# A change to a kernel

A Trainium2 kernel in Tile. Each change is traced through the code before it is run; then its result is given, and at the end why.

## The inputs

From the reference program:

~~~python
D_MODEL = 1024
BATCH = 1
SEQ = 2048
DEPTH = 1
GRID_W = 64
CTX_LEN = 256
D_MIX = D_MODEL
D_S5 = D_MIX // 2
S5_GROUP = 16
S5_GROUPS = D_S5 // S5_GROUP
S5_STATE = 64
D_LRU = D_MIX - D_S5
LRU_HEADS = 8
LRU_HEAD_DIM = D_LRU // LRU_HEADS
CONV_W = 4
CONV_LEFT = CONV_W // 2
LRU_C = 8.0
D_IN = D_S5 + 2 * D_LRU
D_FF = -(-(8 * D_MODEL) // (3 * 256)) * 256
N_DIR = 2
EPS = 1e-6
kernel_name = "hybrid_s5_rglru_dit_block"
_drawn_inputs = setup_inputs
def setup_inputs(seed: int = 0) -> dict:
    key = jax.random.key(seed)
    ks = jax.random.split(key, 32)
    f32 = jnp.float32
    def nrm(k, shape, scale):
        return scale * jax.random.normal(k, shape, f32)
    L, G, N, P = DEPTH, S5_GROUPS, S5_STATE, S5_GROUP
    n_idx = jnp.arange(N, dtype=f32)
    a_pow_c = jax.random.uniform(ks[24], (L, N_DIR, D_LRU), f32, 0.9, 0.999)
    a0 = a_pow_c ** (1.0 / LRU_C)
    return {
        "x": nrm(ks[0], (BATCH, SEQ, D_MODEL), 1.0),
        "c": nrm(ks[1], (BATCH, D_MODEL), 1.0),
        "ctx": nrm(ks[2], (BATCH, CTX_LEN, D_MODEL), 1.0),
        "c_ctx": nrm(ks[3], (D_MODEL,), 1.0),
        "w_ada": nrm(ks[4], (L, D_MODEL, 6 * D_MODEL), D_MODEL ** -0.5),
        "b_ada": nrm(ks[5], (L, 6 * D_MODEL), 0.02),
        "norm_gains": 1.0 + nrm(ks[6], (L, 4, D_MODEL), 0.05),
        "w_in": nrm(ks[7], (L, D_MODEL, D_IN), D_MODEL ** -0.5),
        "s5_a_re": -0.5 + nrm(ks[8], (L, N_DIR, G, N), 0.01),
        "s5_a_im": math.pi * n_idx + nrm(ks[9], (L, N_DIR, G, N), 0.01),
        "s5_log_dt": jax.random.uniform(ks[10], (L, N_DIR, G), f32, math.log(1e-3), math.log(1e-1)),
        "s5_b_re": nrm(ks[11], (L, N_DIR, G, N, P), (2 * P) ** -0.5),
        "s5_b_im": nrm(ks[12], (L, N_DIR, G, N, P), (2 * P) ** -0.5),
        "s5_c_re": nrm(ks[13], (L, N_DIR, G, P, N), (2 * N) ** -0.5),
        "s5_c_im": nrm(ks[14], (L, N_DIR, G, P, N), (2 * N) ** -0.5),
        "s5_d": nrm(ks[15], (L, D_S5), 1.0),
        "s5_w_glu": nrm(ks[16], (L, D_S5, D_S5), D_S5 ** -0.5),
        "s5_b_glu": nrm(ks[17], (L, D_S5), 0.01),
        "lru_conv_w": nrm(ks[18], (L, CONV_W, D_LRU), CONV_W ** -0.5),
        "lru_conv_b": nrm(ks[19], (L, D_LRU), 0.01),
        "lru_w_rg": nrm(ks[20], (L, N_DIR, LRU_HEADS, LRU_HEAD_DIM, LRU_HEAD_DIM), LRU_HEAD_DIM ** -0.5),
        "lru_b_rg": nrm(ks[21], (L, N_DIR, D_LRU), 0.01),
        "lru_w_ig": nrm(ks[22], (L, N_DIR, LRU_HEADS, LRU_HEAD_DIM, LRU_HEAD_DIM), LRU_HEAD_DIM ** -0.5),
        "lru_b_ig": nrm(ks[23], (L, N_DIR, D_LRU), 0.01),
        "lru_lambda": jnp.log(a0) - jnp.log1p(-a0),
        "w_out": nrm(ks[25], (L, D_MIX, D_MODEL), D_MIX ** -0.5),
        "w_ffn_in": nrm(ks[26], (L, D_MODEL, 2 * D_FF), D_MODEL ** -0.5),
        "w_ffn_out": nrm(ks[27], (L, D_FF, D_MODEL), D_FF ** -0.5),
    }
def setup_inputs(seed=0):
    import zlib
    import numpy as np
    out = dict(_drawn_inputs(seed))
    spreads = {}
    factors = {'ctx': 116.838,
     's5_a_re': 64.0,
     's5_a_im': 61.112,
     's5_log_dt': 64.0,
     's5_b_re': 64.0,
     's5_b_im': 64.0,
     's5_c_re': 64.0,
     's5_c_im': 64.0,
     's5_w_glu': 2.784,
     's5_b_glu': 200.0,
     'lru_conv_b': 5.479,
     'lru_b_rg': 64.0,
     'lru_b_ig': 42.917}
    for name, (base, spread) in spreads.items():
        noise = np.random.default_rng([zlib.crc32(name.encode()), seed]).standard_normal(out[name].shape)
        drawn = base * np.exp(spread * noise) if base else spread * noise
        out[name] = jnp.asarray(drawn.astype(out[name].dtype))
    for name, factor in factors.items():
        out[name] = (out[name] * factor).astype(out[name].dtype)
    return out
~~~

## The kernel

This version passes the check below. Parts that the changes do not touch are left out, as marked.

~~~python
import math
from contextlib import ExitStack
from itertools import cycle
import concourse.bass as bass
import concourse.tile as tile
from concourse import mybir
from concourse.masks import make_identity
F32 = mybir.dt.float32
F32R = mybir.dt.float32r
I32 = mybir.dt.int32
AF = mybir.ActivationFunctionType
ALU = mybir.AluOpType
MUL, ADD, SUB = ALU.mult, ALU.add, ALU.subtract
PSUM = bass.MemoryType.PSUM
DRAM = bass.MemoryType.DRAM
D = 1024
KT = 8
SEQ = 2048
CTX = 256
# ... lines 20 to 24 left out
NJ = SEQ // T
NC_ = CTX // T
NPOS = NJ + NC_
NCOL = NJ + 2 * NC_
NPAIR = 16
EPS = 1e-6
MAGIC = 1.5 * 2.0 ** 23
TWO_PI = 2.0 * math.pi
C_C, C_BADA, C_G = 0, 16, 64
C_BGLU, C_CW, C_CB, C_BRG, C_BIG, C_LAM = 0, 4, 20, 24, 32, 40
XC = 2 + CTX + 3 + SEQ + 1
XO = XC - 3
LAT = CTX + 3
class Hybrid:
    def __init__(self, ctx, tc, A, out):
        self.ctx, self.tc, self.nc, self.A, self.out = ctx, tc, tc.nc, A, out
    def pool(self, es, name, bufs, side="left", **kw):
        kw["side"] = side
        return es.enter_context(self.tc.tile_pool(name=name, bufs=bufs, reuse_waits="tile", **kw))
# ... lines 44 to 55 left out
        mm(ps, wh, xh, start=first, stop=False)
        mm(ps, wh, xl, start=False, stop=False)
        mm(ps, wl, xh, start=False, stop=last)
    def square(self, junk, x, ss):
        self.nc.scalar.activation(junk, x, AF.Square, scale=D ** -0.5, accum_out=ss)
    def rstd(self, pool, out, ss, n, tag):
        nc, v = self.nc, self.nc.vector
        t = pool.tile([128, n], F32, name=f"rs_t{tag}")
        nc.scalar.activation(t, ss, AF.Sqrt, bias=self.eps)
# ... lines 65 to 84 left out
    def run(self):
        nc, tc, ctx = self.nc, self.tc, self.ctx
        self.cp = cp = self.pool(ctx, "const", 1)
        self.dr = ctx.enter_context(tc.tile_pool(name="dram", bufs=1, space=DRAM))
# ... lines 89 to 94 left out
        self.colsA = cp.tile([128, 96], F32, name="colsA")
# ... lines 96 to 98 left out
        self.A2 = cp.tile([128, KT], F32, name="A2")
        self.B2 = cp.tile([128, KT], F32, name="B2")
        self.g1 = cp.tile([128, D], F32, name="g1")
        self.g2 = cp.tile([128, D], F32, name="g2")
# ... lines 103 to 105 left out
        tl = lambda nm, n, sh: [d.tile(sh, F32, name=f"{nm}{i}") for i in range(n)]
# ... lines 107 to 116 left out
        self.OSD = tl("OSD", 16, [128, D])
        self.X1D = tl("X1D", 16, [128, D])
        self.VD = [[d.tile([128, 4, 512], F32, name=f"V{h}{nm}") for nm in self.OPS] for h in range(2)]
        self.AD = {nm: [d.tile([128, SEQ // 2], F32, name=f"{nm}_{f}") for f in range(NFF // 2)] for nm in self.PRODUCTS}
# ... lines 121 to 130 left out
    ENDS = (range(6), range(6, 8))
    def front(self):
        self.ies, self.ues = ExitStack(), ExitStack()
# ... lines 134 to 139 stand in the diff
            nc = self.nc
            with self.tc.manual_schedule(engines={nc.tensor.engine, nc.scalar.engine, nc.vector.engine}):
                vec = self.vectors(ves)
# ... lines 143 to 147 left out
                for _ in range(3):
                    next(prep)
                for _ in vec:
                    pass
                next(self.u)
                ves.close()
                next(self.u)
            for _ in self.u:
                next(prep, None)
            self.rest = self.rest_pass(self.ies)
            for _ in prep:
                next(self.rest)
    def mix(self):
        def run(gen, fill):
            owed = 0.0
            for want in gen:
# ... lines 164 to 170 stand in the diff
            self.ies.close()
        with ExitStack() as es:
            fill = first()
            for _ in range(self.AHEAD):
                next(fill)
            with self.tc.manual_schedule(engines={self.nc.tensor.engine}):
                run(self.s5_main(es), fill)
                for _ in fill:
                    pass
            next(lru)
        self.mm = (lru, aes, bes)
    def mix2(self):
        lru, aes, bes = self.mm
        self.fes = ExitStack()
        fill = {}
        nc = self.nc
        with self.tc.manual_schedule(engines={nc.tensor.engine, nc.scalar.engine, nc.vector.engine}):
            for kind, n in lru:
                if not fill:
                    fill = self.lru_fill(self.fes)
                for _ in range(n):
                    next(fill[kind], None)
            for f in fill.values():
                for _ in f:
                    pass
# ... lines 196 to 203 stand in the diff
        nc, A = self.nc, self.A
        p = self.pool(es, "vec", 1, side="right")
        wp = self.pool(es, "vecw", 5, side="right")
        ps = self.pool(es, "vecps", 1, space=PSUM)
# ... lines 208 to 210 left out
        nc.sync.dma_start(ra[16:64, :], A["b_ada"][0].rearrange("(k p) -> k p", p=128))
        nc.sync.dma_start(ra[64:96, :], A["norm_gains"][0].rearrange("i (k p) -> (i k) p", p=128))
        lent = [self.ht(i) for i in (7, 10, 0, 1, 2, 3, 11)] + [self.wx(i) for i in range(4)]
        ada = [q.bitcast(F32).rearrange("p a f -> p (a f)") for q in lent]
        ada += [wp.tile([128, D], F32, name="wada") for _ in range(16 - len(ada))]
        for i, w in enumerate(ada):
            k, h = divmod(i, 2)
            nc.sync.dma_start(w, A["w_ada"][0, k * 128:(k + 1) * 128, h * D:(h + 1) * D])
# ... lines 219 to 231 left out
        pa = ps.tile([128, 512], F32, name="vr0")
        nc.tensor.transpose(pa[:, :96], ra, self.ident[:96, :96])
        nc.vector.tensor_copy(self.colsA, pa[:, :96])
        nc.scalar.activation(self.cs.rearrange("p k c -> p c k"),
                             self.colsA[:, 0:16].rearrange("p (c k) -> p c k", c=2), AF.Silu)
        nc.scalar.activation(cz[:, :, 0:2], self.cs, AF.Copy)
        pb = ps.tile([128, 512], F32, name="vrb")
        vr = ps.tile([128, 512], F32, name="vr")
# ... lines 240 to 244 left out
        nc.tensor.transpose(pb[:, :48], rb, self.ident[:48, :48])
        nc.vector.tensor_copy(self.colsB, pb[:, :48])
        rows = p.tile([128, 512], F32, name="vrow")
        nc.vector.tensor_copy(rows, vr)
        acc = ps.tile([128, 512], F32, name="vr0")
        for j in range(4):
            nc.tensor.transpose(acc[:, j * 128:(j + 1) * 128], rows[:, j * 128:(j + 1) * 128], self.ident)
        av = acc.rearrange("p (j h i x) -> p h i j x", j=4, h=2, i=2)[:, :, :, :, 0:2]
        b1 = p.tile([128, 8], F32, name="b1")
        nc.vector.tensor_scalar(b1, self.colsA[:, C_BADA + 8:C_BADA + 16], 1.0, None, op0=ADD)
        bc = lambda ap: ap.rearrange("p (i j) -> p i j", i=2).unsqueeze(3).to_broadcast([128, 2, 4, 2])
        b1v, a1v = (q.rearrange("p (i j) c -> p i j c", i=2) for q in (self.B1, self.A1))
        nc.vector.tensor_tensor(b1v, av[:, 0], bc(self.colsA[:, C_BADA:C_BADA + 8]), op=ADD)
        nc.vector.tensor_tensor(a1v, av[:, 1], bc(b1), op=ADD)
        nc.vector.tensor_tensor(a1v, a1v, bc(self.colsA[:, C_G:C_G + 8]), op=MUL)
    def load_w_in(self, col0, pool, stage, place=None, late=False):
        ws = []
        src = self.A["w_in"][0].rearrange("(k p) f -> p k f", p=128)
        for m in range(len(place or range(4))):
            c0 = col0 + m * 128
            if place:
                wh, wl = (t.rearrange("p a (b f) -> p (a b) f", f=128) for t in place[m])
            else:
                wh, wl = (pool.tile([128, KT, 128], F32R, name=f"win{nm}{m}") for nm in "hl")
            raw = stage()
            self.nc.sync.dma_start(raw, src[:, :, c0:c0 + 128])
            if late:
                ws.append((wh, wl, raw))
                continue
            self.split(wh, wl, raw)
            ws.append((wh, wl))
        return ws
    HT = 12
    def ht(self, i):
        return self.htp.tile([128, 2, 512], F32R, name=f"ht{i % self.HT}")
# ... lines 280 to 296 left out
    def u_pass(self, es):
        nc, A = self.nc, self.A
        sp = self.pool(es, "us", 2)
        whole = lambda i: self.ht(i).bitcast(F32).rearrange("p a f -> p (a f)")
        def load(n):
# ... lines 302 to 307 left out
            tiles = []
# ... lines 309 to 324 left out
        def turn(n, tiles, hts, ks):
            cond = 1 if n == 0 else 0
            ntok = 128 * len(tiles)
            for k in ks:
# ... lines 329 to 331 left out
                ht = self.ht(8 * n + k)
# ... lines 333 to 343 left out
        def product(n, m, hts, after):
            ntok = 512 if n else CTX
            pu = psu.tile([128, 512], F32, name="pu")
            wh, wl = ws[m]
# ... lines 348 to 365 left out
        xs = load(0)
# ... lines 367 to 381 left out
        nxt = load(1)
# ... lines 383 to 389 left out
        raw = lambda: xp.tile([128, D], F32, name="xt").rearrange("p (k f) -> p k f", k=KT)
        for n in range(1, 5):
            nxt, nh = None, []
            if n < 4:
                nxt = load(n + 1)
# ... lines 395 to 409 left out
    def exp(self, p, x, tag, want_em1, n=(128, 32)):
# ... lines 411 to 413 left out
        xc, k, r, q, s = t("x"), t("k"), t("r"), t("q"), t("s")
# ... lines 415 to 435 left out
    def s5_prep(self, es):
        nc, A, v = self.nc, self.A, self.nc.vector
        p = self.pool(es, "s5p", 1, side="right")
        st = self.pool(es, "s5st", 2, side="right")
        ps = self.pool(es, "s5pps", 2, side="right", space=PSUM)
# ... lines 441 to 467 left out
        for c, nm in enumerate(("s5_b_re", "s5_b_im")):
# ... lines 469 to 474 left out
        for c, nm in enumerate(("s5_c_re", "s5_c_im")):
# ... lines 476 to 480 left out
        dt, _ = self.exp(p, ld, "d", False)
# ... lines 482 to 487 left out
        p1, p2 = 6.28125, 8115.0 * 2.0 ** -22
        p3 = TWO_PI - p1 - p2
# ... lines 490 to 651 left out
    def s5_tables(self, p, st, fh, fl):
# ... lines 653 to 657 left out
        for k in range(NPAIR):
# ... lines 659 to 669 left out
            nc.scalar.activation(f, f, AF.Sin, scale=-math.pi, bias=hpi)
            v.scalar_tensor_tensor(tb[:, :, 1, :], w, 2.0, f, op0=MUL, op1=MUL)
            nc.scalar.activation(w, w, AF.Square)
            nc.scalar.activation(tb[:, :, 0, :], w, AF.Identity, scale=-2.0, bias=1.0)
            nc.sync.dma_start(self.TAB[k], tb)
            yield
    def s5_main(self, es):
# ... lines 677 to 679 left out
        psv = self.pool(es, "s5psv", 2, side="right", space=PSUM)
        self.psy = psy = self.pool(es, "s5psy", 1, side="right", space=PSUM)
        mm = nc.tensor.matmul
        def load(k):
            r0 = (k % 4) * 32
            u = p.tile([128, 2, NCOL], F32, name="u", bufs=3)
# ... lines 686 to 690 left out
            pc = p.tile([128, 512], F32, name="pc", bufs=3)
            nc.sync.dma_start(pc, self.PKC[k // 4][k % 4])
            md = p.tile([128, 256], F32, name="md", bufs=3)
# ... lines 694 to 697 left out
        def states(k, d, data):
            pe, tb, u = data[:3]
            c0 = 0 if d == 0 else NC_
            pv = psv.tile([128, 2, 512], F32, name="pv")
            for c in range(2):
                for g in range(2):
                    h = slice(g * 64, (g + 1) * 64)
                    mm(pv[h, c, :NPOS], pe[:, d, c, h], u[:, g, c0:c0 + NPOS], start=True, stop=True)
            vv = pv[:, :, :NPOS] if d == 0 else pv[:, :, NPOS - 1::-1]
            cb = tb[:, d, 0, :].unsqueeze(1).to_broadcast([128, 2, NPOS])
            sb = tb[:, d, 1, :].unsqueeze(1).to_broadcast([128, 2, NPOS])
# ... lines 709 to 714 left out
            rho = self.rho[:, d * 16 + k:d * 16 + k + 1].to_broadcast([128, NPOS])
# ... lines 716 to 718 left out
            cb = tb[:, d, 0, NC_ - 1:NPOS - 1].unsqueeze(1).to_broadcast([128, 2, NJ])
            sb = tb[:, d, 1, NC_ - 1:NPOS - 1].unsqueeze(1).to_broadcast([128, 2, NJ])
            xa, xb = z.tile([128, 2, NJ], F32, name="xa"), z.tile([128, 2, NJ], F32, name="xb")
            sf = p.tile([128, 2, NJ], F32, name=f"sf{d}")
            v.tensor_tensor(xa, zs, cb, op=MUL)
# ... lines 724 to 730 stand in the diff
            yt = p.tile([128, 2, NJ], F32, name="yt")
            py = [psy.tile([128, 512], F32, name=f"py{g}")[:, :NJ] for g in range(2)]
            for g in range(2):
# ... lines 734 to 747 left out
        for k in range(NPAIR):
            sts = [states(k, 0, data)]
            nxt = load(k + 1) if k + 1 < NPAIR else None
            yield self.S5_FILL
            sts.append(states(k, 1, data))
# ... lines 753 to 755 left out
            data = nxt
# ... lines 757 to 759 left out
    def rest_pass(self, es):
        nc = self.nc
        st = self.pool(es, "ist", 2)
        ps = self.pool(es, "ips", 2, space=PSUM)
        MORE = 4
        places = cycle([lambda i=i: self.wx(i) for i in range(MORE)] + [lambda i=i: self.ht(i) for i in range(32, 40)])
        def fetch(n, k):
            ntok = 512 if n else CTX
            ht = next(places)()
            y = st.tile([128, 512], F32, name="hty", bufs=4)
            nc.sync.dma_start(y[:, :ntok], self.HD[n][k][:, :ntok])
            self.split(ht[:, 0, :ntok], ht[:, 1, :ntok], y[:, :ntok])
            return ht
        hts = self.hts
        for n, after in ((4, 0), (0, 1), (1, 2), (2, 3), (3, None)):
            ntok = 512 if n else CTX
            nxt = []
            def more(upto):
                if after is not None:
                    nxt.extend(fetch(after, k) for k in range(len(nxt), upto))
            for i in range(6 if n else 2):
                more(min(MORE, i + 1 if n else 2 * i + 2))
                pu = ps.tile([128, 512], F32, name="pu")
                wh, wl = self.wrest[i]
                for k in range(KT):
                    self.mm3(pu[:, :ntok], wh[:, k, :], wl[:, k, :], hts[k][:, 0, :ntok], hts[k][:, 1, :ntok],
                             k == 0, k == KT - 1)
                self.end_rest(n, i + 2, pu, st.tile([128, 512], F32, name="iev"))
                yield 5.4 if n else 2.8
            more(KT)
# ... lines 790 to 798 stand in the diff
        lam = cB[:, C_LAM:C_LAM + 8]
        z, w, s2, q, ccol, ncol = sm("lz"), sm("lw"), sm("ls2"), sm("lq"), sm("lc"), sm("lnc")
        v.tensor_scalar(z, lam, -1.0, None, op0=MUL)
        v.tensor_tensor(z, z, lam, op=ALU.min)
        w, _ = self.exp(p, z, "l", False, (128, 8))
# ... lines 804 to 812 left out
        v.tensor_tensor(q, q, w, op=MUL)
        v.tensor_scalar(z, lam, -1.0, 0.0, op0=MUL, op1=ALU.max)
        v.tensor_tensor(q, q, z, op=ADD)
# ... lines 816 to 828 stand in the diff
                    hs = slice(h * 64, (h + 1) * 64)
# ... lines 830 to 861 stand in the diff
        def scans(d, r, i_, t):
            v.tensor_tensor(i_, i_, t, op=MUL)
            if d == 0:
                scan(t[:, 0:CTX], r[:, 0:CTX], i_[:, 0:CTX], 0.0)
                scan(t[:, LAT:XO], r[:, LAT:XO], i_[:, LAT:XO], t[:, CTX - 1:CTX])
            else:
                scan(t[:, CTX - 1::-1], r[:, CTX - 1::-1], i_[:, CTX - 1::-1], 0.0)
                scan(t[:, XO - 1:LAT - 1:-1], r[:, XO - 1:LAT - 1:-1], i_[:, XO - 1:LAT - 1:-1], t[:, 0:1])
        rows = lambda q, t0, n: q[:, LAT:XO].rearrange("p (c t r) -> p c t r", c=8, t=T)[:, :, t0:t0 + n]
        def gated(m, y, gg, t0=0, n=T):
            cs = slice(t0 * SEQ // T, (t0 + n) * SEQ // T)
# ... lines 873 to 910 stand in the diff
                yield "o", 1
                if m == 3:
                    yield "a", 1
                for h in halves:
                    s = pb.tile([128, H], F32, name="lsq", bufs=2)
                    sq = s[:, :h.stop - h.start]
                    nc.scalar.activation(sq, r[:, h], AF.Square)
                    v.scalar_tensor_tensor(ts[d][:, h], sq, 1.0, ts[d][:, h], op0=ADD, op1=MUL)
                yield "o", 1
                if m == 3:
# ... lines 921 to 941 stand in the diff
                gg = ri[1][1][:, :SEQ]
                nc.sync.dma_start(gg, self.GGD[m])
            y = xc if m < 3 else ts[0]
            if m < 3:
# ... lines 946 to 959 stand in the diff
        return raw
    def split_w_out(self, pool, raws):
        ws = []
        for k, raw in enumerate(raws):
            wh, wl = pool.tile([128, D], F32R, name=f"woh{k}"), pool.tile([128, D], F32R, name=f"wol{k}")
            self.split(wh, wl, raw)
            ws.append((wh, wl))
        return ws
    def mm3r(self, ps, xh, xl, wh, wl, first, last):
        mm = self.nc.tensor.matmul
        mm(ps, xh, wh, start=first, stop=False)
        mm(ps, xh, wl, start=False, stop=False)
        mm(ps, xl, wh, start=False, stop=last)
    def lru_fill(self, es):
        nc, A, v = self.nc, self.A, self.nc.vector
        p = self.pool(es, "gw", 1, side="right")
        st = self.pool(es, "gst", 2, side="right")
        ps = self.pool(es, "gps", 4, side="right", space=PSUM)
        wg = p.tile([128, 4, 512], F32, name="wg")
        nc.sync.dma_start(wg, A["s5_w_glu"][0].rearrange("(k p) f -> p k f", p=128))
        W = 256
        self.evict = lambda: None
        def unit(end):
            self.evict()
            self.evict = end
        def load_g(n):
            y = st.tile([128, 4, W], F32, name="gy", bufs=3)
            nc.sync.dma_start(y, self.YD[:, :, n])
            return y
        def load_o(i):
# ... lines 990 to 996 stand in the diff
                if n < 6:
                    gy.append(load_g(n + 2))
                z = st.tile([128, 4, W], F32, name="gz")
                for m0 in (0, 2):
                    pg = ps.tile([128, 2, W], F32, name="pgl")
                    for m in (m0, m0 + 1):
                        for k in range(4):
                            nc.tensor.matmul(pg[:, m - m0], wg[:, k, m * 128:(m + 1) * 128], gy[n][:, k],
                                             start=k == 0, stop=k == 3)
                    def end(n=n, m0=m0, pg=pg, z=z):
                        for m in (m0, m0 + 1):
                            nc.scalar.activation(z[:, m], pg[:, m - m0], AF.Sigmoid,
                                                 bias=self.colsB[:, C_BGLU + m:C_BGLU + m + 1])
# ... lines 1010 to 1022 stand in the diff
                    po = ps.tile([128, 512], F32, name="pgl")
                    for k in range(4):
                        nc.tensor.matmul(po, ys[i][:, k], wo[k][:, cs], start=k == 0, stop=k == 3)
                    def end(i=i, h=h, o=o, po=po, cs=cs):
                        nc.scalar.activation(o[:, cs], po, AF.Copy)
                        if h:
                            nc.scalar.dma_start(self.OSD[i], o)
# ... lines 1030 to 1051 stand in the diff
            yield
            end = None
            for i in range(3):
                pa = ps.tile([128, 512], F32, name="pgl")
                for k in range(0, KT, 2):
# ... lines 1057 to 1060 left out
                    load()
                    load()
                    if end:
# ... lines 1064 to 1072 stand in the diff
                            nc.tensor.matmul(pr, sel[:, h, :], acc, start=True, stop=True)
                            nc.scalar.activation(self.g1[:, h * 512:(h + 1) * 512], pr, AF.Copy)
                        return
                    pr = ps.tile([128, 512], F32, name="pgl")
                    for m in range(8):
                        nc.tensor.matmul(pr[:, 2 * m:2 * m + 1], acc[:, m % 4 * 128:(m % 4 + 1) * 128],
                                         sel[:, m // 4, 0:1], start=True, stop=True)
                    pv = pr[:, 0:16].rearrange("p (m t) -> p m t", t=2)[:, :, 0]
# ... lines 1081 to 1091 stand in the diff
        nc, A = self.nc, self.A
        for k in range(KT):
            w = tile()
            nc.sync.dma_start(w, A["w_ada"][0, k * 128:(k + 1) * 128, i * D:(i + 1) * D])
            c = self.cs[:, k, 0:1]
            if k == 0:
                nc.gpsimd.tensor_scalar(acc, w, c, 0.0, op0=MUL, op1=ADD)
            else:
                nc.gpsimd.tensor_scalar(w, w, c, 0.0, op0=MUL, op1=ADD)
                nc.gpsimd.tensor_tensor(acc, acc, w, op=ADD)
            yield
    def ada_row(self, g, i, gi, rows, bank):
        nc = self.nc
        gain, bias = rows(), rows()
        nc.sync.dma_start(gain, self.A["norm_gains"][0, gi:gi + 1, :].to_broadcast([128, D]))
        nc.sync.dma_start(bias, self.A["b_ada"][:, i * D:(i + 1) * D].to_broadcast([128, D]))
        for h in range(2):
# ... lines 1109 to 1111 left out
            nc.vector.tensor_tensor(g[:, cs], bias[:, cs], pa, op=ADD)
            nc.vector.tensor_tensor(g[:, cs], gain[:, cs], g[:, cs], op=MUL)
    OPS = ("B11", "T1", "T2", "B21", "T3", "B22", "T4")
    def ffn(self):
        nc, A, v = self.nc, self.A, self.nc.vector
        xsrc = A["x"][0].rearrange("(b p t) d -> b p t d", b=2, t=T)
        with ExitStack() as es:
# ... lines 1119 to 1121 left out
            xes, oes, yes, fes = (ExitStack() for _ in range(4))
# ... lines 1123 to 1126 left out
            pst = self.pool(es, "fpst", 2, space=PSUM)
            pso = self.pool(oes, "fpso", 3, space=PSUM)
            wo = self.wo
            def tile_out(it):
                o = ow.tile([128, D], F32, name="oy", bufs=3)
# ... lines 1132 to 1137 left out
                xt = xp.tile([128, D], F32, name="fx1", bufs=3)
                nc.sync.dma_start(xt, xsrc[it % 2, :, it // 2, :])
                for h in range(2):
                    cs = slice(h * 512, (h + 1) * 512)
                    po = pso.tile([128, 512], F32, name=f"fpg{h}")
                    for k in range(4):
                        self.mm3r(po, yh[:, k], yl[:, k], wo[k][0][:, cs], wo[k][1][:, cs], k == 0, k == 3)
                    v.tensor_tensor(o[:, cs], po, o[:, cs], op=ADD)
                return it, xt, o
            junk = xp.tile([128, D], mybir.dt.bfloat16, name="fjunk")
            def residual(it, xt, o):
# ... lines 1149 to 1151 left out
                v.scalar_tensor_tensor(o, o, rs, self.g1, op0=MUL, op1=MUL)
# ... lines 1153 to 1155 left out
            def norm(xt):
# ... lines 1157 to 1159 left out
                xn = xp.tile([128, D], F32, name="xn", bufs=6)
                nc.scalar.activation(xn, xt, AF.Copy, scale=rs)
                return xn
            def turned(xns, q, y, vec=False):
# ... lines 1164 to 1166 left out
                if vec:
                    v.tensor_scalar(y, tp, self.A2[:, q:q + 1], self.B2[:, q:q + 1], op0=MUL, op1=ADD)
                else:
                    nc.scalar.activation(y, tp, AF.Identity, scale=self.A2[:, q:q + 1], bias=self.B2[:, q:q + 1])
                return y
            def turn(n, xns, ks):
                V = dict(zip(self.OPS, self.VD[n // 2]))
                for k in ks:
                    fy = lambda nm, p=xp: p.tile([128, 512], F32, name=nm, bufs=2)
                    if n == 0:
                        b11, b21 = (turned(xns, q, first[:, q]) for q in (k, k + 4))
                        self.split(self.pre[0][:, k, 0], self.pre[0][:, k, 1], b11)
                        nc.sync.dma_start(V["B21"][:, k], b21)
                    elif n == 1:
                        b11, b21 = first[:, k], first[:, k + 4]
# ... lines 1182 to 1191 left out
                    else:
                        for i, nm in enumerate(("T3", "B22") if n % 2 else ("B11", "B21")):
                            nc.sync.dma_start(V[nm][:, k], turned(xns, k + 4 * i, fy(f"fy{i}"), n == 3 and i))
            first = fp.tile([128, KT, 512], F32, name="fy")
            self.pre = [self.hop.tile([128, 4, 2, 512], F32R, name=f"op{i}") for i in range(self.NPRE)]
            outs, res, xns = [], [], []
            for it in range(17):
                if it < 16:
                    outs.append(tile_out(it))
                if it >= 1:
                    res.append(residual(*outs[it - 1]))
                if 2 <= it < 17:
                    xns.append(norm(*res[it - 2]))
                for n in range(3):
                    ks = {6: (0, 1), 7: (2, 3)}.get(it - 4 * n)
                    if ks:
                        turn(n, xns[4 * n:4 * n + 4], ks)
# ... lines 1209 to 1215 stand in the diff
            self.wes.close()
            def tail():
                for r in res[len(xns):]:
                    xns.append(norm(*r))
                turn(3, xns[12:], range(4))
                xes.close()
            self.ffn_in(tail)
        self.ffn_out()
    def sums(self, half, k, pool, tag, bufs):
        nc, v = self.nc, self.nc.vector
        V = dict(zip(self.OPS, self.VD[half]))
        a, b = (pool.tile([128, 1024], F32, name=f"{tag}{i}" if bufs == 1 else tag, bufs=bufs) for i in range(2))
        b11, b21, b12, b22 = a[:, :512], a[:, 512:], b[:, :512], b[:, 512:]
        for nm, y in (("B11", b11), ("T3", b12), ("B22", b22), ("B21", b21)):
            nc.sync.dma_start(y, V[nm][:, k])
        for nm, o, x, y in (("T1", b11, b12, b11), ("T3", b12, b22, b12), ("T2", b22, b22, b11), ("T4", b21, b22, b21)):
            v.tensor_tensor(o, x, y, op=SUB)
            nc.sync.dma_start(V[nm][:, k], o)
# ... lines 1234 to 1242 left out
    def load_w_in2(self, ff):
        raw = []
        for g in range(2):
            r = self.wrp.tile([128, KT, 128], F32, name="fraw")
            f0 = g * DF + ff * 128
            self.nc.sync.dma_start(r, self.A["w_ffn_in"][0, :, f0:f0 + 128].rearrange("(k p) f -> p k f", p=128))
            raw += [r[:, 0:4], r[:, 4:8]]
        return raw
    def ffn_in(self, tail):
        nc, A, v = self.nc, self.A, self.nc.vector
        with ExitStack() as es:
# ... lines 1254 to 1256 left out
            ps = self.pool(es, "fps", 6, space=PSUM)
            def weights(raw):
                a11, a12, a21, a22 = raw
                s = [self.wrp.tile([128, 4, 128], F32, name=f"fs{i}", bufs=1) for i in range(3)]
# ... lines 1261 to 1267 left out
                for src in (a11, s[0], s[1], a12, s[2], s[3], a22):
# ... lines 1269 to 1274 left out
                    ws.append(w)
                return ws
            stage = lambda: ep.tile([128, D], F32, name="faf", bufs=2)
            g2 = self.ada_sum(5, self.g2, stage)
            order = [f + h * (NFF // 2) for f in range(NFF // 2) for h in range(2)]
            for half in range(2):
                ops = [None] * 7 if half else self.pre + [None] * (7 - self.NPRE)
                for step in range(NFF):
                    if half == 0 and step in (4, 6, 8, 10):
                        self.sums(1, step // 2 - 2, ep, "faf", 2)
                    if half == 0 and 11 <= step < 20:
                        next(g2, None)
                    if (half, step) == (0, 20):
                        self.ada_row(self.g2, 5, 3, stage, lambda: ps.tile([128, 512], F32, name="fp"))
# ... lines 1289 to 1341 left out
        for nm, y in (("S3", s3), ("S1", a21), ("S2", a11), ("S4", a12)):
            nc.sync.dma_start(AD[nm][f], y)
    PRODUCTS = {"A11": "B11", "A12": "B21", "S1": "T1", "S2": "T2", "S4": "B22", "S3": "T3", "A22": "T4"}
    def ffn_out(self):
        nc, A, v = self.nc, self.A, self.nc.vector
        osrc = self.out[0].rearrange("(b p t) d -> b p t d", b=2, t=T)
        NK, LAST, H = NFF // 2, self.LAST, D // 2
        with ExitStack() as es:
# ... lines 1350 to 1354 left out
            ps = self.pool(es, "gops", 1, space=PSUM)
# ... lines 1356 to 1358 left out
            def block(nm, k):
                raw = st.tile([128, H], F32, name="graw", bufs=4)
# ... lines 1361 to 1380 left out
            def load(an, bn, k, ts):
                raw = matrix(bn, k, ts[0] > 0)
# ... lines 1383 to 1476 left out
~~~

## The check

Each version is built for the chip and then run in the instruction-level simulator with its race detector on. The run must end, and the outputs must be finite and agree with the reference within bounds. A version can fail by a data race, a semaphore race, a deadlock, NaN or inf, wrong values, a read of memory that it has not written, or a refusal by the build. The simulator fills memory that was never written with NaN and refuses most reads of bytes that still belong to an earlier tile. Tile gives a tile its slot at its first write; tiles of one tag take their slots in the order in which the code first writes them, while other ready work may be reordered; a deadlock over slots is found when the kernel is built. The race detector takes semaphore waits and drains, with what follows from them, as order. Queue order serves between TensorE's matmuls and transposes, except in the row-tile case below; on another engine it does not order a compute instruction's write after an earlier compute instruction's read, whatever the distance. It also counts as data races, when nothing orders them, two engines on one PSUM bank and 32-partition quadrant, reads included; two matmuls from different row tiles of one tiling mode into one bank and quadrant; and two Pool instructions in which different Q7 cores both read or both write the same 16 partitions, the cores being counted from each operand's start partition. A wait on an engine's compute instruction covers its earlier compute instructions. Most reads of SBUF or PSUM bytes last written under another tensor's name are refused, padding included.

## Change 1, to the kernel above

~~~diff
--- before.py
+++ after.py
@@ -134,6 +134,8 @@
         self.wip = self.pool(self.ies, "winp", 1)
         self.wxp = self.pool(self.ies, "winx", 1)
         self.htp = self.pool(self.ies, "htp", 1)
+        for i in (8, 9, 4, 5, 6, 7, 0, 1, 2, 3, 10, 11):
+            self.ht(i)
         with ExitStack() as pes, ExitStack() as ves:
             prep = self.s5_prep(pes)
             next(prep)
@@ -164,7 +166,7 @@
                 owed += want
                 while owed > 0:
                     owed -= next(fill, 1e9)
-        aes, bes, self.wes = ExitStack(), ExitStack(), ExitStack()
+        aes, bes, self.wes, self.les = ExitStack(), ExitStack(), ExitStack(), ExitStack()
         lru = self.lru(aes, bes)
         def first():
             yield from self.rest
@@ -196,8 +198,6 @@
             self.evict()
     def mix3(self):
         lru, aes, bes = self.mm
-        aes.close()
-        self.wo = self.split_w_out(self.pool(self.wes, "wo_b", 1), self.woraw)
         self.fes.close()
         bes.close()
     def vectors(self, es):
@@ -724,7 +724,7 @@
             v.tensor_tensor(xb, zs, sb, op=MUL)
             r = (lambda q: q) if d == 0 else (lambda q: q[:, ::-1])
             v.tensor_tensor(sf[:, 0], r(xa[:, 0]), r(xb[:, 1]), op=SUB)
-            v.tensor_tensor(sf[:, 1], r(xa[:, 1]), r(xb[:, 0]), op=ADD)
+            self.last_sf = v.tensor_tensor(sf[:, 1], r(xa[:, 1]), r(xb[:, 0]), op=ADD)
             return sf
         def outputs(k, data, sts):
             u, pc, md = data[2:]
@@ -790,9 +790,10 @@
             hts = nxt
     def lru(self, es, bes):
         nc, A, v = self.nc, self.A, self.nc.vector
-        self.lrup = p = self.pool(es, "lru", 1)
-        p2 = self.pool(es, "lru2", 2)
-        ps = self.pool(es, "lrups", 2, space=PSUM)
+        p = self.pool(es, "lru", 1)
+        p2 = self.pool(self.les, "lru2", 2)
+        p3 = self.pool(self.les, "lru3", 1)
+        ps = self.pool(self.les, "lrups", 2, space=PSUM)
         cB = self.colsB
         CH = [(c0, min(512, XO + 1 - c0)) for c0 in range(0, XO + 1, 512)]
         sm = lambda nm: p.tile([128, 8], F32, name=nm)
@@ -816,13 +817,13 @@
         v.tensor_scalar(ccol, q, 8.0, None, op0=MUL)
         v.tensor_scalar(ncol, q, -8.0, None, op0=MUL)
         def load(m):
-            xs = p.tile([128, XC], F32, name="xs")
+            xs = p3.tile([128, XC], F32, name="xs")
             nc.gpsimd.memset(xs[:, 0:2], 0.0)
             nc.gpsimd.memset(xs[:, 2 + CTX:2 + LAT], 0.0)
             nc.gpsimd.memset(xs[:, XC - 1:XC], 0.0)
             nc.sync.dma_start(xs[:, 2:2 + CTX], self.XRD[m][:, 0:CTX])
             nc.sync.dma_start(xs[:, 2 + LAT:XC - 1], self.XRD[m][:, CTX:CTX + SEQ])
-            wr = p.tile([128, 4, 128], F32, name="lwr")
+            wr = p3.tile([128, 4, 128], F32, name="lwr")
             nc.gpsimd.memset(wr, 0.0)
             for i, nm in enumerate(("lru_w_rg", "lru_w_ig")):
                 for h in range(2):
@@ -830,32 +831,34 @@
                     nc.sync.dma_start(wr[hs, i::2, hs], A[nm][0, :, 2 * m + h].rearrange("d a b -> a d b"))
             return xs, wr
         def conv(m, xs):
-            xc = p2.tile([128, XO + 1], F32, name="xc")
+            xc = p3.tile([128, XO + 1], F32, name="xc", bufs=2)
             cw = lambda i: cB[:, C_CW + i * 4 + m:C_CW + i * 4 + m + 1]
             nc.gpsimd.memset(xc[:, XO:], 0.0)
             v.tensor_scalar(xc[:, :XO], xs[:, 0:XO], cw(0), cB[:, C_CB + m:C_CB + m + 1], op0=MUL, op1=ADD)
             for i in range(1, 4):
                 v.scalar_tensor_tensor(xc[:, :XO], xs[:, i:i + XO], cw(i), xc[:, :XO], op0=MUL, op1=ADD)
             return xc
-        def parts(wr, xc):
-            wh, wl = (p.tile([128, 4, 128], F32R, name=nm, bufs=2) for nm in ("lwh", "lwl"))
+        def part_tiles():
+            return (tuple(p.tile([128, 4, 128], F32R, name=nm, bufs=2) for nm in ("lwh", "lwl")),
+                    [tuple(p.tile([128, n], F32R, name=f"{nm}{j}") for nm in ("xh", "xl")) for j, (c0, n) in enumerate(CH)])
+        def parts(wr, xc, tiles=None):
+            (wh, wl), ps_ = tiles or part_tiles()
             self.split(wh, wl, wr)
-            ps_ = []
-            for j, (c0, n) in enumerate(CH):
-                xh, xl = (p.tile([128, n], F32R, name=f"{nm}{j}") for nm in ("xh", "xl"))
+            for (c0, n), (xh, xl) in zip(CH, ps_):
                 self.split(xh, xl, xc[:, c0:c0 + n])
-                ps_.append((xh, xl))
             return wh, wl, ps_
-        def gates(m, d, wh, wl, parts):
-            ri = [(pb.tile([128, XO + 1], F32, name=nm, bufs=1) if (2 * m + d) % 3 == 2 else
-                   p2.tile([128, XO + 1], F32, name=nm)) for nm in ("lr", "li")]
-            for (c0, n), (xh, xl) in zip(CH, parts):
+        def gate_tiles(m, d):
+            return [pb.tile([128, XO + 1], F32, name=nm, bufs=1) if (2 * m + d) % 3 == 2 else
+                    p2.tile([128, XO + 1], F32, name=nm) for nm in ("lr", "li")]
+        def gates(m, d, ri, wh, wl, parts):
+            for j, ((c0, n), (xh, xl)) in enumerate(zip(CH, parts)):
                 for gt, cb in ((0, C_BRG), (1, C_BIG)):
                     pg = (psb if gt else ps).tile([128, 512], F32, name="pg")
                     self.mm3(pg[:, :n], wh[:, d * 2 + gt], wl[:, d * 2 + gt], xh, xl, True, True)
                     nc.scalar.activation(ri[gt][:, c0:c0 + n], pg[:, :n], AF.Sigmoid,
                                          bias=cB[:, cb + d * 4 + m:cb + d * 4 + m + 1])
-            return ri
+                if j == 1 and m and d == 0:
+                    yield "g", 1
         H = (XO + 1) // 2
         halves = (slice(0, H), slice(H, XO + 1))
         scan = lambda o, a, b, x0: v.tensor_tensor_scan(o, a, b, x0, op0=MUL, op1=ADD)
@@ -873,38 +876,41 @@
             gv = gg[:, cs].rearrange("p (t r c) -> p t r c", t=n, c=8)
             v.tensor_tensor(gv, rows(y, t0, n).rearrange("p c t r -> p t r c"), gv, op=MUL)
             nc.sync.dma_start(self.YLRU[:, m, cs], gg[:, cs])
+        first, ri = part_tiles(), [gate_tiles(0, d) for d in range(2)]
         xs, wr = load(0)
-        xc = conv(0, xs)
-        x = parts(wr, xc)
+        with self.tc.issue_after(self.last_sf.ins):
+            xc = conv(0, xs)
+        x = parts(wr, xc, first)
         yield None
         pb = self.pool(bes, "lrub", 2, side="right")
         psb = self.pool(bes, "lrupsb", 2, side="right", space=PSUM)
-        yield "g", 4
+        yield from gates(0, 0, ri[0], *x)
         xs, wr = load(1)
-        ri, old = [gates(0, 0, *x)], None
         yield "g", 3
-        ri.append(gates(0, 1, *x))
+        yield from gates(0, 1, ri[1], *x)
+        old = None
+        times = lambda d: v.tensor_tensor(ri[d][1], ri[d][1], xc, op=MUL)
         for m in range(4):
-            for d in range(2):
-                v.tensor_tensor(ri[d][1], ri[d][1], xc, op=MUL)
+            times(0)
             if old:
                 gated(*old)
             if m < 3:
                 xn = conv(m + 1, xs)
             else:
+                times(1)
                 gg = pb.tile([128, XO + 1], F32, name="li", bufs=1)[:, :SEQ]
                 nc.sync.dma_start(gg, self.GGD[m])
-                raws = [p2.tile([128, XO + 1], F32, name="xc") for _ in range(2)]
+                raws = [p3.tile([128, XO + 1], F32, name="xc", bufs=2) for _ in range(2)]
                 self.woraw = [self.raw_w_out(raws[k // 2][:, k % 2 * D:(k % 2 + 1) * D], 4 + k) for k in range(4)]
             ts = [pb.tile([128, XO + 1], F32, name="lt") for _ in range(2)]
             for d in range(2):
                 nc.scalar.activation(ts[d], ri[d][0], AF.Tanh, scale=ccol[:, d * 4 + m:d * 4 + m + 1])
                 if d:
                     yield "o", 1
-                elif m < 3:
+                    if m == 3:
+                        yield "a", 1
+                else:
                     yield "g", 1
-                else:
-                    yield "a", 1
             for d in range(2):
                 r = ri[d][0]
                 nc.scalar.activation(r, r, AF.Exp, scale=ncol[:, d * 4 + m:d * 4 + m + 1])
@@ -921,21 +927,22 @@
                     yield "a", 1
             if m < 3:
                 x = parts(wr, xn)
+                times(1)
             for d in range(2):
                 nc.scalar.activation(ts[d], ts[d], AF.Sqrt)
                 if d == 0:
                     yield "o", 1
-                if m == 3:
-                    yield "a", 1
             if m == 3:
-                for _ in range(6):
+                for i in range(8):
                     yield "o", 1
-                    yield "a", 1
+                    if i < 7:
+                        yield "a", 1
             if m < 2:
                 xs, wr = load(m + 2)
             nxt = []
             if m < 3:
-                nxt.append(gates(m + 1, 0, *x))
+                nxt.append(gate_tiles(m + 1, 0))
+                yield from gates(m + 1, 0, nxt[0], *x)
             scans(0, *ri[0], ts[0])
             scans(1, *ri[1], ts[1])
             if m < 3:
@@ -946,14 +953,17 @@
                 v.tensor_tensor(y[:, LAT:XO], ts[0][:, LAT:XO], ts[1][:, LAT:XO], op=ADD)
             old = m, y, gg
             if m < 3:
-                yield "og"[m < 2], 3
-            if m < 3:
-                nxt.append(gates(m + 1, 1, *x))
+                yield "g", 2
+                nxt.append(gate_tiles(m + 1, 1))
+                yield from gates(m + 1, 1, nxt[1], *x)
                 xc = xn
             ri = nxt
         for t0, n in ((0, 2), (2, 6)):
             v.tensor_tensor(rows(y, t0, n), rows(ts[0], t0, n), rows(ts[1], t0, n), op=ADD)
             gated(*old, t0, n)
+        self.les.close()
+        es.close()
+        self.wo = self.split_w_out(self.pool(self.wes, "wo_b", 1), self.woraw)
         yield "a", 99
     def raw_w_out(self, raw, k):
         self.nc.sync.dma_start(raw, self.A["w_out"][0, k * 128:(k + 1) * 128, :])
@@ -990,7 +1000,7 @@
             y = st.tile([128, 4, 128], F32, name="osy", bufs=4)
             nc.sync.dma_start(y, self.YS5[:, :, i * 128:(i + 1) * 128])
             return y
-        gy = [load_g(n) for n in range(2)]
+        gy, there = [load_g(n) for n in range(2)], []
         wo = [self.raw_w_out(p.tile([128, D], F32, name=f"wo{k}"), k) for k in range(4)]
         def glu():
             for n in range(8):
@@ -1010,13 +1020,14 @@
                         if m0:
                             v.tensor_tensor(z, z, gy[n], op=MUL)
                             nc.sync.dma_start(self.YS5[:, :, n * W:(n + 1) * W], z)
+                            there.extend(range(2 * n, 2 * n + 2))
                     unit(end)
                     yield
         def out():
-            ys = [load_o(i) for i in range(2)]
+            ys = []
             for i in range(16):
-                if i < 14:
-                    ys.append(load_o(i + 2))
+                while len(ys) < min(i + 3, len(there)):
+                    ys.append(load_o(len(ys)))
                 o = st.tile([128, D], F32, name="oso")
                 for h in range(2):
                     cs = slice(h * 512, (h + 1) * 512)
@@ -1030,22 +1041,22 @@
                     unit(end)
                     yield
         def ada():
-            few = self.lrup.tile([128, 4, 128], F32, name="lwr").rearrange("p a f -> p (a f)")
+            aux = p.tile([128, 4, 512], F32, name="wg")
+            few, acc, gain, bias = aux[:, 0], aux[:, 1], aux[:, 2:4].rearrange("p a f -> p (a f)"), self.g2
             cz, sel = few[:, :256].rearrange("p (k c) -> p k c", c=32), few[:, 256:].rearrange("p (h c) -> p h c", h=2)
             nc.gpsimd.memset(few, 0.0)
             nc.scalar.activation(cz[:, :, 0], self.cs[:, :, 0], AF.Copy)
             for q in range(4):
                 nc.gpsimd.memset(sel[q * 32:q * 32 + 1, q % 2, :], 1.0)
-            gb = self.lrup.tile([128, XC], F32, name="xs")[:, :2 * D].rearrange("p (i f) -> p i f", i=2)
-            nc.sync.dma_start(gb[:, 0], A["norm_gains"][0, 1:2, :].to_broadcast([128, D]))
-            nc.sync.dma_start(gb[:, 1], A["b_ada"][:, 2 * D:3 * D].to_broadcast([128, D]))
+            nc.sync.dma_start(gain, A["norm_gains"][0, 1:2, :].to_broadcast([128, D]))
+            nc.sync.dma_start(bias, A["b_ada"][:, 2 * D:3 * D].to_broadcast([128, D]))
             ws = []
             def load():
                 i, k = divmod(len(ws), KT)
                 if i < 3:
                     w = st.tile([128, 4, W], F32, name=("gy", "gy", "gy", "gz", "gz")[len(ws) % 5],
                                 **({"bufs": 3} if len(ws) % 5 < 3 else {})).rearrange("p a f -> p (a f)")
-                    nc.sync.dma_start(w, A["w_ada"][0, k * 128:(k + 1) * 128, (i + 2) * D:(i + 3) * D])
+                    self.last_ada = nc.sync.dma_start(w, A["w_ada"][0, k * 128:(k + 1) * 128, (i + 2) * D:(i + 3) * D])
                     ws.append(w)
             for _ in range(5):
                 load()
@@ -1064,9 +1075,8 @@
                         end()
                         end = None
                     yield
-                acc = self.lrup.tile([128, 4, 128], F32R, name="lwh", bufs=2).bitcast(F32).rearrange("p a f -> p (a f)")
                 nc.scalar.activation(acc, pa, AF.Copy)
-                def end(i=i, acc=acc):
+                def end(i=i):
                     if i == 0:
                         for h in range(2):
                             pr = ps.tile([128, 512], F32, name="pgl")
@@ -1081,11 +1091,11 @@
                     nc.scalar.activation(self.B2 if i == 1 else self.A2, pv, AF.Copy)
             end()
             yield
-            bias = lambda i: self.colsA[:, C_BADA + 8 * i:C_BADA + 8 * i + 8]
-            v.tensor_tensor(self.g1, gb[:, 1], self.g1, op=ADD)
-            v.tensor_tensor(self.g1, gb[:, 0], self.g1, op=MUL)
-            v.tensor_tensor(self.B2, self.B2, bias(3), op=ADD)
-            v.tensor_tensor(self.A2, self.A2, bias(4), op=ADD)
+            col = lambda i: self.colsA[:, C_BADA + 8 * i:C_BADA + 8 * i + 8]
+            v.tensor_tensor(self.g1, bias, self.g1, op=ADD)
+            v.tensor_tensor(self.g1, gain, self.g1, op=MUL)
+            v.tensor_tensor(self.B2, self.B2, col(3), op=ADD)
+            v.tensor_tensor(self.A2, self.A2, col(4), op=ADD)
             v.scalar_tensor_tensor(self.A2, self.A2, 1.0, self.colsA[:, C_G + 16:C_G + 24], op0=ADD, op1=MUL)
         return {"g": glu(), "o": out(), "a": ada()}
     def ada_sum(self, i, acc, tile):
@@ -1209,7 +1219,8 @@
                 if it == 11:
                     fes.close()
                 if it == 13:
-                    self.raw = self.load_w_in2(0)
+                    with self.tc.issue_after(self.last_ada.ins):
+                        self.raw = self.load_w_in2(0)
                 if it == 15:
                     yes.close()
             oes.close()
~~~

### Trace

1. Hunks in order.
 - front: twelve `self.ht(i)` calls whose results are dropped; tags ht0..ht11.
 - mix: `self.les` added. mix3: `aes.close()` and `split_w_out` leave.
 - s5_main: `self.last_sf` names the last vector op of a state.
 - lru pools: `p` in aes; `p2` (lr, li), `p3` (xs, lwr, xc) and PSUM `lrups` in les.
 - load, conv: xs, lwr and xc move to p3. parts, gates: tiles are made outside; gates becomes a generator.
 - lru loop: `times(1)` later, "g"/"o"/"a" yields redistributed; the tail closes les and es and splits w_out.
 - lru_fill: `there` gates `load_o`; ada scratch moves from `lrup` to a second `wg` tile plus `self.g2`.
 - ffn: `load_w_in2(0)` under `issue_after(self.last_ada.ins)`.

2. ht calls. Order (8,9,4,5,6,7,0,1,2,3,10,11) names each of the 12 tags once, shape unchanged. A slot is taken at first write, and these objects are never written or read, so no slot is held and no wait is added. Only the order in which tags become known can differ. Closed.

3. How many "g" does glu receive before ada takes `wg`? glu has 8 × 2 = 16 units.
 - `gates(0,0)` and `gates(0,1)` yield nothing, because the yield needs `m`. `yield "g", 3` gives 3.
 - Each m in 0..2: one after Tanh d=0, one inside `gates(m+1,0)` at j=1, then `"g", 2`: 4 each, 12 in all. Total 15.
 - m=3: d=0 takes the `else` branch, "g",1. Total 16.
 The next yields are "o",1 and only then "a",1. So all matmuls reading the first `wg` are emitted before `aux` is first written by `nc.gpsimd.memset(few, 0.0)`.

4. Is the end of unit 15 emitted before ada reuses gy and gz? It reads gy[7] and z. `unit(end)` runs it when the next unit registers; the "o" between the last "g" and the first "a" is an out unit, whose `unit(end)` evicts it. The gy load in ada therefore follows every emitted reader of the old tiles. With scalar, vector and tensor in written order, no instruction waits on a later one. Closed.

5. Can `ys[i]` be missing in out()? Each m gives "o": 1 (d=1), 2 for each d in the Exp loop = 4, 1 at Sqrt: 6.
 - m=0, first "o": 3+1 = 4 glu units, ends 0..2 have run, `there` = 0,1. `min(3, 2)` loads 0 and 1; ys[0] exists. That unit evicts end 3, giving 4 entries. i=2 (fifth "o") uses min(5,4): ys[2] exists.
 - m=1: 8 units. At i=3, ends 0..6 have run, `there` has 6; i=3..5 are covered, then 8.
 - m=2: 12 units, i=6..8. At the first "o", `there` has 10.
 - m=3: 16 units, i=9..11 in six, then eight more "o" give i=12..15. `there` is 16 after the first.
 The total is 18+6+8 = 32 = 16×2. Each YS5 write of width 256 covers blocks 2n and 2n+1, and `there.extend` follows its DMA, so every load is written after its store. The live osy tiles are i, i+1, i+2, against 4 buffers.

6. ada scratch. `aux` is [128,4,512]: few = aux[:,0], 512 wide, memset in full; acc = aux[:,1], filled by the copy of pa before `end` reads it; gain = aux[:,2:4] is 1024 wide, DMA-filled. The tag's shape matches `wg`, so no growth. acc is now one buffer for three i: `end` for i is called inside the chunks of i+1, before the activation that refills acc, and the final `end()` follows i=2. Each reader precedes the next writer. fp32 operands in SBUF are legal for the matmul. Lines 1057 to 1060 are left out; the printed cz and sel keep their shapes.

7. `bias = self.g2`, a const tile [128,1024]. It is written by DMA and read by `v.tensor_tensor(self.g1, bias, ...)`. The next writer printed is `ada_sum(5, self.g2, stage)` in ffn_in, later; Tile orders that Pool write after the vector read. g1 is written by both halves at i=0 before its read. The old column lambda is renamed `col`, and both uses follow. Closed.

8. Late `times(1)`. The lambda reads `ri` and `xc` at call time. For m<3 it runs after `parts(wr, xn)`, while `xc = xn` and `ri = nxt` come at the end, so it multiplies with x of m. The Exp and Square passes touch only r, ts and the `lsq` scratch, so i is untouched until `scans(1, ...)`, which follows. For m=3 both times precede the raws.

9. The xc tag has 2 slots: conv 0..3, then two raws. raws[0] takes conv(2)'s slot, whose last reader is `gated(*old)` at m=3, emitted earlier. raws[1] takes conv(3)'s slot, read by parts(3) in m=2 and by times(0), times(1), both emitted earlier. No reader comes after its successor's first write.

10. Single-buffer tiles. The xs of load(1) follows conv(0); lwr of load(1) follows parts(0). load(m+2) follows conv(m+1) and parts(wr, xn). `first` is consumed once, so lwh/lwl see four generations. xh/xl for m+1 are written after gates(m,1). gates(m+1,0) yields with its two pg already given their sigmoids; an inserted glu unit uses gps banks. PSUM has no new collision.

11. Pool close. p opens first, then p2, p3, ps; `les.close()` then `es.close()` is the reverse order. wo_b opens on the left while gw and lrub are on the right. The old mix3 also opened it before `fes.close()`. Does wo_b overwrite raws that it still reads? wo_b is 8 × 4096 = 32768 bytes. With p starting at the same base: lwh/lwl 4 × 2048 = 8192, xh/xl 2 × 2308 × 4 = 18464, hence 26656 plus small columns. p2 adds 4 × 2308 × 4 = 36928, ending near 63.6 KB. wo_b ends inside p2's lr/li, so the p3 raws are clear of it. Those lr/li bytes were last used by scans already emitted, which tile reuse waits cover. The reads of raws after the pool's close are traced before any ffn pool is opened.

12. Does ada still touch a closed pool? Twelve "a" come before the tail, and ada has 14 yields (1 + 12 + 1), so two remain for `"a", 99`. Its storage is in the `p`/`st`/`ps` of lru_fill and const; no printed line uses `lrup` any more, and fes closes in mix3. Closed.

13. last_sf is set in s5_main before `next(lru)`; the NoSync edge goes from conv's vector instructions to an earlier vector instruction that cannot depend on them. last_ada is the last w_ada load of `ada()`, on sync, set in mix2 before ffn; its slot needs earlier matmuls only, none of which needs `fraw`. Neither edge closes a cycle. They add order and remove none.

14. Weighing. The moved lines balance in count: 16 "g" before `wg` is taken again, 32 "o" with each block stored before it is loaded. The riskiest new access is the second `wg` tile together with the gy reuse, closed by the "o" that precedes the first "a". Next is wo_b over the closed lru pools, closed by p2 lying between p and p3. Residual doubt rests on unseen lines and on the builder's treatment of unwritten tiles. The forecast is a pass.

Verdict before the run: it passes the check (chance of passing: 84 in 100).

### Result

The version passed the check.

## Why change 1 passed

A near version produced NaN or inf:

~~~text
NonfiniteError: YS5_127 has 65536 nan elements, 100%
~~~

From that version to this one:

~~~diff
--- before.py
+++ after.py
@@ -1001,5 +1001,5 @@
             nc.sync.dma_start(y, self.YS5[:, :, i * 128:(i + 1) * 128])
             return y
-        gy = [load_g(n) for n in range(2)]
+        gy, there = [load_g(n) for n in range(2)], []
         wo = [self.raw_w_out(p.tile([128, D], F32, name=f"wo{k}"), k) for k in range(4)]
         def glu():
@@ -1021,11 +1021,12 @@
                             v.tensor_tensor(z, z, gy[n], op=MUL)
                             nc.sync.dma_start(self.YS5[:, :, n * W:(n + 1) * W], z)
+                            there.extend(range(2 * n, 2 * n + 2))
                     unit(end)
                     yield
         def out():
-            ys = [load_o(i) for i in range(2)]
+            ys = []
             for i in range(16):
-                if i < 14:
-                    ys.append(load_o(i + 2))
+                while len(ys) < min(i + 3, len(there)):
+                    ys.append(load_o(len(ys)))
                 o = st.tile([128, D], F32, name="oso")
                 for h in range(2):
~~~

The weakest place is the order in which `YS5` blocks are stored and loaded. The change leaves only 3 + 1 = 4 glu units before the first "o" of m = 0. At that point ends 0, 1 and 2 have run, so only n = 0 is stored, which is blocks 0 and 1. `end` 3, which stores blocks 2 and 3, runs only when the first out unit calls `unit(end)`, after that unit's loads.

The near version loads blocks 0 and 1, then `load_o(i + 2)` takes block 2 in the same step. At i = 2 it takes block 4 while only blocks 0 to 3 are stored. A load written in the code before its store gets no dependency on that store, so it reads DRAM that was never written. The message fits one such load: 128 × 4 × 128 = 65536 elements, all NaN. It names no block; block 2 is likely.

`while len(ys) < min(i + 3, len(there))` admits only stored blocks, because `there.extend` follows the store. Each `ys[i]` still exists when used: 2 entries at i = 0, 4 at i = 2, 6 at i = 3. The kernel before the change needed no gate. Its `yield "g", 4`, its `yield "g", 3` and the `yield "g", 1` after the first Tanh of m = 0 gave 8 units before the first "o", so ends 0 to 6 had stored blocks 0 to 5. The rule comes from the code and the simulator's NaN fill.

On a chip. No chip run of this version is shown, and a pass in the simulator leaves that open.

The trace in hindsight. The forecast was right. Step 5 decided it: it ran glu and out together, found `there` = 0,1 at the first "o", and showed every load after its store. Recounted: 16 "g", 32 "o", 12 "a" before the tail, 14 yields in ada, and 26656 + 36928 = 63584 bytes all hold. Step 14 ranked the second `wg` tile as riskiest; the near version's run shows the `YS5` loads were. Steps 2 and 13 rested partly on builder behaviour, step 6 on left-out lines 1057 to 1060, and step 11 on an assumed pool layout. The pass settles these doubts for the checker.

To carry over. When a change moves yields between interleaved generators that pass data through DRAM, recount for the first trips how many stores have been written before each prefetching load, including a store deferred to the next unit.
